# Attention stage: new place for the transpose and copy-out of the reciprocal softmax sums, and a new interleave of products with the last turns

A Trainium2 kernel in raw Bass, reviewed for correctness before it was run.

## The reference

~~~python
import jax, jax.numpy as jnp
from jax import lax
import numpy as np
D_MODEL = 1024
BATCH = 1
SEQ = 2048
DEPTH = 2
CHUNK = 64
N_MIXERS = 2
N_ATTN_LAYERS = (DEPTH + 1) // 2
N_RNN_LAYERS = DEPTH // 2
ATTN_HEADS = 16
ATTN_HEAD_DIM = D_MODEL // ATTN_HEADS
ATTN_WIDTH = ATTN_HEADS * ATTN_HEAD_DIM
Q_BLOCK = 128
RNN_WIDTH = D_MODEL
RNN_BLOCK_WIDTH = 256
RNN_BLOCKS = RNN_WIDTH // RNN_BLOCK_WIDTH
CONV_WIDTH = 4
LRU_C = 8.0
DEEPNORM_ALPHA = (2.0 * DEPTH) ** 0.25
DEEPNORM_BETA = (8.0 * DEPTH) ** -0.25
LN_EPS = 1e-5
kernel_name = "fox_rglru_deepnorm_hybrid"
def layer_norm(x, g, b):
    xf = x.astype(jnp.float32)
    mu = jnp.mean(xf, axis=-1, keepdims=True)
    var = jnp.mean(jnp.square(xf - mu), axis=-1, keepdims=True)
    y = (xf - mu) * lax.rsqrt(var + LN_EPS) * g.astype(jnp.float32) + b.astype(jnp.float32)
    return y.astype(x.dtype)
def forgetting_attention(x, w_in, b_f, w_out):
    B, S, _ = x.shape
    H, Dh = ATTN_HEADS, ATTN_HEAD_DIM
    proj = jnp.einsum("bsd,de->bse", x, w_in)
    q, k, v, gate = jnp.split(proj[..., :4 * ATTN_WIDTH], 4, axis=-1)
    f_logit = proj[..., 4 * ATTN_WIDTH:].astype(jnp.float32) + b_f.astype(jnp.float32)
    cum = jnp.cumsum(jax.nn.log_sigmoid(f_logit), axis=1).transpose(0, 2, 1)
    def heads(t):
        return t.reshape(B, S, H, Dh).transpose(0, 2, 1, 3)
    q = heads(q) * (Dh ** -0.5)
    k = heads(k)
    v = heads(v)
    outs = []
    for blk in range(S // Q_BLOCK):
        q0 = blk * Q_BLOCK
        q1 = q0 + Q_BLOCK
        s = jnp.einsum("bhqd,bhkd->bhqk", q[:, :, q0:q1], k[:, :, :q1]).astype(jnp.float32)
        s = s + cum[:, :, q0:q1, None] - cum[:, :, None, :q1]
        causal = (q0 + jnp.arange(Q_BLOCK))[:, None] >= jnp.arange(q1)[None, :]
        p = jax.nn.softmax(jnp.where(causal, s, -jnp.inf), axis=-1)
        outs.append(jnp.einsum("bhqk,bhkd->bhqd", p.astype(v.dtype), v[:, :, :q1]))
    o = jnp.concatenate(outs, axis=2).transpose(0, 2, 1, 3).reshape(B, S, ATTN_WIDTH)
    return jnp.einsum("bse,ed->bsd", o * jax.nn.silu(gate), w_out)
def rglru_block(x, w_in, conv_w, conv_b, w_a, b_a, w_i, b_i, lam, w_out):
    B, S, _ = x.shape
    proj = jnp.einsum("bsd,de->bse", x, w_in)
    u, gate = jnp.split(proj, 2, axis=-1)
    u_pad = jnp.pad(u, ((0, 0), (CONV_WIDTH - 1, 0), (0, 0)))
    u = conv_b + sum(u_pad[:, tap:tap + S] * conv_w[tap] for tap in range(CONV_WIDTH))
    ub = u.reshape(B, S, RNN_BLOCKS, RNN_BLOCK_WIDTH)
    r = jax.nn.sigmoid(jnp.einsum("bsnc,ncd->bsnd", ub, w_a).reshape(B, S, RNN_WIDTH) + b_a)
    i = jax.nn.sigmoid(jnp.einsum("bsnc,ncd->bsnd", ub, w_i).reshape(B, S, RNN_WIDTH) + b_i)
    log_a = -LRU_C * r.astype(jnp.float32) * jax.nn.softplus(-lam.astype(jnp.float32))
    a = jnp.exp(log_a)
    bterm = jnp.sqrt(-jnp.expm1(2.0 * log_a)) * (i * u).astype(jnp.float32)
    def combine(left, right):
        a1, b1 = left
        a2, b2 = right
        return a1 * a2, a2 * b1 + b2
    _, h = lax.associative_scan(combine, (a, bterm), axis=1)
    y = h.astype(x.dtype) * jax.nn.silu(gate)
    return jnp.einsum("bse,ed->bsd", y, w_out)
def setup_inputs(seed: int = 0) -> dict:
    key = jax.random.key(seed)
    ks = jax.random.split(key, 16)
    nA, nR = N_ATTN_LAYERS, N_RNN_LAYERS
    f32 = jnp.float32
    x = jax.random.normal(ks[0], (BATCH, SEQ, D_MODEL), f32)
    ln_g = 1.0 + 0.02 * jax.random.normal(ks[1], (DEPTH, D_MODEL), f32)
    ln_b = 0.02 * jax.random.normal(ks[2], (DEPTH, D_MODEL), f32)
    attn_w_in = jax.random.normal(ks[3], (nA, D_MODEL, 4 * ATTN_WIDTH + ATTN_HEADS), f32) * D_MODEL ** -0.5
    attn_b_f = jax.random.uniform(ks[4], (nA, ATTN_HEADS), f32, 1.0, 4.0)
    attn_w_out = jax.random.normal(ks[5], (nA, ATTN_WIDTH, D_MODEL), f32) * (ATTN_WIDTH ** -0.5 * DEEPNORM_BETA)
    rnn_w_in = jax.random.normal(ks[6], (nR, D_MODEL, 2 * RNN_WIDTH), f32) * D_MODEL ** -0.5
    rnn_conv_w = jax.random.normal(ks[7], (nR, CONV_WIDTH, RNN_WIDTH), f32) * CONV_WIDTH ** -0.5
    rnn_conv_b = 0.02 * jax.random.normal(ks[8], (nR, RNN_WIDTH), f32)
    rnn_w_a = jax.random.normal(ks[9], (nR, RNN_BLOCKS, RNN_BLOCK_WIDTH, RNN_BLOCK_WIDTH), f32) * RNN_BLOCK_WIDTH ** -0.5
    rnn_b_a = 0.02 * jax.random.normal(ks[10], (nR, RNN_WIDTH), f32)
    rnn_w_i = jax.random.normal(ks[11], (nR, RNN_BLOCKS, RNN_BLOCK_WIDTH, RNN_BLOCK_WIDTH), f32) * RNN_BLOCK_WIDTH ** -0.5
    rnn_b_i = 0.02 * jax.random.normal(ks[12], (nR, RNN_WIDTH), f32)
    a0 = jax.random.uniform(ks[13], (nR, RNN_WIDTH), f32, 0.9, 0.999)
    rnn_lambda = jnp.log(a0) - jnp.log1p(-a0)
    rnn_w_out = jax.random.normal(ks[14], (nR, RNN_WIDTH, D_MODEL), f32) * (RNN_WIDTH ** -0.5 * DEEPNORM_BETA)
    return {
        "x": x, "ln_g": ln_g, "ln_b": ln_b,
        "attn_w_in": attn_w_in, "attn_b_f": attn_b_f, "attn_w_out": attn_w_out,
        "rnn_w_in": rnn_w_in, "rnn_conv_w": rnn_conv_w, "rnn_conv_b": rnn_conv_b,
        "rnn_w_a": rnn_w_a, "rnn_b_a": rnn_b_a, "rnn_w_i": rnn_w_i, "rnn_b_i": rnn_b_i,
        "rnn_lambda": rnn_lambda, "rnn_w_out": rnn_w_out,
    }
def reference(x, ln_g, ln_b, attn_w_in, attn_b_f, attn_w_out, rnn_w_in, rnn_conv_w,
              rnn_conv_b, rnn_w_a, rnn_b_a, rnn_w_i, rnn_b_i, rnn_lambda, rnn_w_out):
    for layer in range(DEPTH):
        idx = layer // N_MIXERS
        if layer % N_MIXERS == 0:
            h = forgetting_attention(x, attn_w_in[idx], attn_b_f[idx], attn_w_out[idx])
        else:
            h = rglru_block(x, rnn_w_in[idx], rnn_conv_w[idx], rnn_conv_b[idx],
                            rnn_w_a[idx], rnn_b_a[idx], rnn_w_i[idx], rnn_b_i[idx],
                            rnn_lambda[idx], rnn_w_out[idx])
        x = layer_norm(DEEPNORM_ALPHA * x + h, ln_g[layer], ln_b[layer])
    return x
_drawn_inputs = setup_inputs
def setup_inputs(seed=0):
    import zlib
    import numpy as np
    out = dict(_drawn_inputs(seed))
    spreads = {}
    factors = {'rnn_conv_b': 5.87, 'rnn_b_a': 64.0, 'rnn_b_i': 55.859}
    for name, (base, spread) in spreads.items():
        noise = np.random.default_rng([zlib.crc32(name.encode()), seed]).standard_normal(out[name].shape)
        drawn = base * np.exp(spread * noise) if base else spread * noise
        out[name] = __import__('jax').numpy.asarray(drawn.astype(out[name].dtype))
    for name, factor in factors.items():
        out[name] = (out[name] * factor).astype(out[name].dtype)
    return out
~~~

## The kernel before

This version passed the check below.

Parts that the change does not touch are left out, as marked.

~~~python
import itertools
from contextlib import ExitStack
import concourse.bass as bass
from concourse import mybir
P = 128
BANK = 512
ALU = mybir.AluOpType
ACT = mybir.ActivationFunctionType
F32 = mybir.dt.float32
F32R = mybir.dt.float32r
BF16 = mybir.dt.bfloat16
AX_X = mybir.AxisListType.X
HEADS = 16
HEAD_DIM = 64
CONV_WIDTH = 4
LRU_C = 8.0
LN_EPS = 1e-5
ALPHA = (2.0 * 2) ** 0.25
STRIP = 256
MASKED = 1e30
class Alloc:
    def __init__(self, nc, ctx, stage):
        self.nc, self.ctx, self.stage = nc, ctx, stage
    def sb(self, name, shape, dt=F32):
        return self.ctx.enter_context(self.nc.sbuf_tensor(f"{self.stage}_{name}", shape, dt))
    def ps(self, name, shape, dt=F32):
        return self.ctx.enter_context(self.nc.psum_tensor(f"{self.stage}_{name}", shape, dt))
    def sem(self, name):
        return self.nc.alloc_semaphore(f"{self.stage}_{name}")
def raw(ap):
    return ap.bitcast(F32)
HELD = {}
def project(nc, stage, x, w, groups, gate_bias=None, cum=None):
# ... lines 34 to 37 left out
    ident = HELD["ident"] = HELD["memory"].enter_context(nc.sbuf_tensor("ident", [P, P], F32))
    S, D = x.shape
    KC = D // P
    ST = S // P
    NS = S // BANK
    MT = STRIP // P
    TILES = MT * NS
    RING = 4
    EARLY = 2 * TILES
    WARM = 6
    w_v = w.rearrange("(c p) f -> p c f", p=P)
    strips = [(kind, col + j * STRIP, j, dst, g) for g, (kind, col, n, dst) in enumerate(groups) for j in range(n)]
    LAST = len(strips)
    FS = [kind for kind, *_ in strips].index("rows")
    WIDE = STRIP + HEADS
    SOFT = (FS + 1) * TILES + RING
# ... lines 54 to 67 left out
    with ExitStack() as ctx:
# ... lines 69 to 178 left out
        def gpsimd(pool):
            nc.gpsimd.memset(ident[:, :], 0.0).then_inc(ident_ready, 1)
            pool.wait_ge(ident_ready, 1)
            nc.gpsimd.affine_select(out=ident[:, :], in_=ident[:, :], compare_op=ALU.not_equal, fill=1.0, base=0,
# ... lines 183 to 188 left out
            for n in range(NS):
                pool.wait_ge(f_dve, 6 * n + 7)
                for k in range(4):
                    pool.dma_start(cum[k, :, n * BANK:(n + 1) * BANK], f_out[n][k]).then_inc(f_stored, 16)
        def tensor(pe):
            pe.wait_ge(ident_ready, 2)
            def turn(t):
# ... lines 196 to 282 left out
        def scalar(act):
            def high(t):
                for b in range(2):
                    act.wait_ge(x_turned, 2 * t + b + 1)
                    nc.scalar.activation(xh[:, 4 * b:4 * b + 4, t * P:(t + 1) * P], tps[(2 * t + b) % 4][:, :, :],
                                         ACT.Copy).then_inc(high_out, 1)
            def evacuate(t):
                kind, _, _, _, g = strips[place(t)[0]]
# ... lines 291 to 296 left out
                if place(t)[0] == FS:
# ... lines 298 to 300 left out
                    nc.scalar.activation(out[:, 0], heads(wide(t, 0)), ACT.Copy)
                    nc.scalar.activation(out[:, 1], heads(wide(t, 1)), ACT.Copy).then_inc(evac_h, 1)
                    return
                nc.scalar.activation(out, source(kind, s), func, scale=scale).then_inc(evac_h, 1)
# ... lines 305 to 334 left out
        def vector(dve, behind):
            def low(t):
                for b in range(2):
                    dve.wait_ge(high_out, 2 * t + b + 1)
                    at = (slice(None), slice(4 * b, 4 * b + 4), slice(t * P, (t + 1) * P))
                    nc.vector.tensor_tensor(xl[at], tps[(2 * t + b) % 4][:, :, :], raw(xh[at]), ALU.subtract)\
                        .then_inc(low_out, 1)
            def split(strip, m, loads):
                u = strip % 2
                n = piece(strip) if m is None else piece(strip, m)
                cols = slice(0, STRIP) if m is None else slice(m * P, (m + 1) * P)
                dve.wait_ge(w_loaded[u if m is None else m], 16 * loads)
                if strip >= 2:
                    dve.wait_ge(products, tile_done(strip - 2))
# ... lines 349 to 352 left out
            def take_low(t):
                kind, _, _, _, g = strips[place(t)[0]]
                if not split_in(kind):
                    return
                scale = -HEAD_DIM ** -0.5 if kind == "split" and g == 0 else 1.0
# ... lines 358 to 375 left out
            def forget_sums(n):
# ... lines 377 to 386 left out
                nc.vector.tensor_copy(f_out[n][0].bitcast(F32R), fcum).then_inc(f_dve, 1)
                nc.vector.tensor_scalar(f_out[n][2].bitcast(F32R), fcum, -1.0, None, ALU.mult).then_inc(f_dve, 1)
                dve.wait_ge(f_dve, 6 * n + 5)
                nc.vector.tensor_tensor(f_out[n][1], fcum, f_out[n][0], ALU.subtract).then_inc(f_dve, 1)
                dve.wait_ge(f_dve, 6 * n + 6)
                nc.vector.tensor_scalar(f_out[n][3], f_out[n][1], -1.0, None, ALU.mult).then_inc(f_dve, 1)
            for t in range(4):
                low(t)
            split(0, 1, 1)
            for c in range(NS):
                for b in range(4):
# ... lines 398 to 406 left out
                    if c + 1 == NS and b == 1:
                        split(2, None, 3)
            nc.vector.memset(fo, 0.0).then_inc(f_dve, 1)
            for strip in range(2, LAST):
                if strip + 1 < LAST:
                    split(strip + 1, None, (strip + 1) // 2 + 2)
                for t in range(strip * TILES, (strip + 1) * TILES):
                    take_low(t)
# ... lines 415 to 417 left out
        HELD["project"] = {
            "programs": (sync, gpsimd, tensor, scalar, vector), "last": LAST - 1,
            "products": lambda e: e.wait_ge(products, LAST * TILES),
            "out": lambda e: e.wait_ge(evac_h, LAST * TILES),
# ... lines 422 to 427 left out
def wait(engine, sem, value):
    if not isinstance(value, int) or value > 0:
        engine.wait_ge(sem, value)
def attend(nc, stage, qs, ks, vs, gs, cum, ys):
    pa, ident = HELD.pop("project"), HELD["ident"]
    pa_sync, pa_gpsimd, pa_tensor, pa_scalar, pa_vector = pa["programs"]
    S = qs.shape[2]
    D = qs.shape[1]
    QT = S // P
    GT = QT // 2
    GW = 2 * P
    STEPS = 2 * QT
    GROUPS = 2 * GT
    PAIRS = D // HEAD_DIM // 2
    PB = BANK // P
    TENSOR_ROWS = ("TVTTSVTVV", "SVTVTTV", "SVVTVTVVTVTTVVVT", "SVVT", "SVVTVSV", "SVSVVVV", "SVVVVVSVVVVT",
                   "STVSTV", "STVSTSVTV", "SVSTTSVV", "STSVTVSVV", "STTSTVSVVVT", "SVVTSTTSVVTSVV", "SSVVTVSVVST",
                   "SVTSTSVSTVT", "SVVVSVTSVVS")
    VECTOR_ROWS = ("LLLLXL", "XLLLL", "XLL", "XL", "XX", "XLLX", "XXL", "XLX", "XLXLXL", "XLXLX", "XLXLXL",
                   "XLXLXLL", "XLXLXXL", "XLXXLX", "XLXLXLX", "XLXLLXLX")
    SCALAR_ROWS = ("HHHHE", "HHE", "HHHMHHE", "HE", "E", "MHE", "HE", "HHMHHE", "HE", "HMHHE", "MHHE", "HHHE",
                   "HMHHE", "HHHME", "HHHE", "HHHEHM")
    n_chunks = [(s % QT) // PB + 1 for s in range(STEPS)]
    first = [sum(n_chunks[:s]) for s in range(STEPS)]
    CH = sum(n_chunks)
    ROWS = 4
    TURN_LAG = 3
    SKIP = 3
    SB, TB = 2, 4
    HG = GT // 2
    LAG = 4
    AR = LAG + 2
    ALL = GROUPS * PAIRS
    assert CH % SB == 0 and CH % TB == 0 and GROUPS % 4 == 0
    def chunks_before(it, s):
        return it * CH + first[s] if s >= 0 else it * CH - CH + first[s + STEPS]
    def width(s, j):
        return min(BANK, (s % QT + 1) * P - j * BANK)
    with ExitStack() as ctx:
        a = Alloc(nc, ctx, stage)
        q1, q2, k1, k2, val, probs, halves = ({} for _ in range(7))
        def rows(t, name, k, dt=F32R):
            t[k] = a.sb(f"{name}{k}", [P, S], dt)
        def values(k):
            val[k] = a.sb(f"val{k}", [P, QT, P], F32R)
        def turned_rows(k):
            halves[k] = a.sb(f"turned{k}", [P, 2, QT, GW], F32R)
        rows(q1, "q1_", 0)
        rows(q2, "q2_", 0)
        rows(k1, "k1_", 0)
        rows(probs, "probs", 0, F32)
        rows(k1, "k1_", 1)
        rows(k2, "k2_", 1)
        values(1)
        rows(probs, "probs", 1, F32)
        rows(q1, "q1_", 1)
        rows(q2, "q2_", 1)
        turned_rows(0)
        rows(k2, "k2_", 0)
        values(0)
        turned_rows(1)
        for k in range(2, ROWS):
            rows(probs, "probs", k, F32)
        gate = a.sb("gate", [HEAD_DIM, 4, GW])
        low_sum = a.sb("low_sum", [HEAD_DIM, 2, GW])
        scale = a.sb("scale", [HEAD_DIM, 2, HG, GW])
        att = a.sb("att", [HEAD_DIM, AR + 2, GW])
        y = a.sb("y", [HEAD_DIM, GW])
        yh = a.sb("yh", [HEAD_DIM, 2, GW], F32R)
        yl = a.sb("yl", [HEAD_DIM, 2, GW], F32R)
        rden_rows = a.sb("rden_rows", [2 * HG, 2, P])
        a.sb("free", [P, P])
        mask = a.sb("mask", [P, BANK])
        least = a.sb("least", [P, ROWS, PB])
        den = a.sb("den", [P, 2, 2 * HG])
        rden = a.sb("rden", [P, 2, 2 * HG])
        sps = [a.ps(f"sps{i}", [P, BANK]) for i in range(SB)]
        tps = [a.ps(f"tps{i}", [P, PB, P]) for i in range(TB)]
        ops = [a.ps(f"ops{i}", [P, 2, GW]) for i in range(2)]
        inverse_sums = nc.dram_tensor("inverse_sums", (2, HG * GW), F32, kind="Internal").ap()
        def result(n):
            if n < ALL - LAG:
                return yh[:, n % 2, :], yl[:, n % 2, :]
            return scale[:, n // HG % 2, n % HG, :].bitcast(F32R), gate[:, n % 4, :].bitcast(F32R)
        waited = a.sem("waited")
        const_ready = a.sem("const_ready")
        ones_ready = [a.sem(f"ones_ready{i}") for i in range(2)]
        head_loaded = [a.sem(f"head_loaded{i}") for i in range(2)]
        val_loaded = [a.sem(f"val_loaded{i}") for i in range(2)]
        first_rows = [a.sem(f"first_rows{i}") for i in range(S // BANK)]
        first_val = [a.sem(f"first_val{i}") for i in range(S // BANK)]
        gate_loaded = [a.sem(f"gate_loaded{i}") for i in range(4)]
        y_stored = [a.sem(f"y_stored{i}") for i in range(2)]
        scored = a.sem("scored")
        scores_out = a.sem("scores_out")
        probs_ready = a.sem("probs_ready")
        turned = a.sem("turned")
        high_out = a.sem("high_out")
        low_out = a.sem("low_out")
        weighed = a.sem("weighed")
        rden_ready = a.sem("rden_ready")
        rden_turned = a.sem("rden_turned")
        rden_out = a.sem("rden_out")
        rden_stored = a.sem("rden_stored")
        scale_loaded = [a.sem(f"scale_loaded{i}") for i in range(2)]
        moved = a.sem("moved")
        joined = a.sem("joined")
        summed = a.sem("summed")
        scaled = a.sem("scaled")
        gated = a.sem("gated")
        y_ready = a.sem("y_ready")
        def sync(sp, behind):
            def head_rows(h):
                return slice(h * HEAD_DIM, (h + 1) * HEAD_DIM) if isinstance(h, int) else bass.ds(h * HEAD_DIM, HEAD_DIM)
            def load_first_head(q):
                lo, hi, A = slice(0, HEAD_DIM), slice(HEAD_DIM, P), HEAD_DIM
                if q == 0:
                    pa["weights"](sp)
                    pa["forget"](sp)
                    pa["stored"](sp, 12)
                    pa["strip"](sp, pa["last"] - 1)
                for c in range(q, q + 1):
                    at = slice(c * BANK, (c + 1) * BANK)
# ... lines 551 to 556 left out
                    for dst, k in ((q2[0][A + 2:A + 4, at], 2), (k2[0][A:A + 2, at], 0)):
                        sp.dma_start(raw(dst), cum[k:k + 2, 0:1, at].rearrange("k h s -> (k h) s"))\
                            .then_inc(first_rows[c], 16)
                    sp.dma_start(raw(val[0][:, c * PB:(c + 1) * PB, :]),
                                 vs[at, 0:1, :].rearrange("(t p) h e -> p t (h e)", p=P)).then_inc(first_val[c], 16)
            def load_head(it, hp, pieces=range(9)):
                h = 2 * it + hp
                rows = head_rows(h)
                one = bass.ds(h, 1) if not isinstance(h, int) else slice(h, h + 1)
                if 0 in pieces:
                    wait(sp, scored, chunks_before(it, QT * (hp + 1)) - CH if hp == 0 else it * CH)
                    wait(sp, weighed, it * GROUPS - GT if hp == 0 else it * GROUPS)
                    sp.sem_inc(waited, 1)
                lo, hi = slice(0, HEAD_DIM), slice(HEAD_DIM, P)
                A = HEAD_DIM
                for n, (dst, src) in enumerate(((q1[hp][lo, :], qs[0, rows, :]), (q1[hp][hi, :], qs[0, rows, :]),
# ... lines 573 to 575 left out
                                 (k2[hp][A:A + 2, :], cum[0:2, one, :].rearrange("k h s -> (k h) s")))):
                    if n not in pieces:
                        continue
                    if n == 6 and hp and isinstance(it, int) and it == 0:
# ... lines 580 to 584 left out
            def load_gate(n):
                h, c = n // GT, n % GT * GW
                wait(sp, gated, 2 * (n - 3))
                sp.dma_start(gate[:, n % 4, :], gs[head_rows(h), c:c + GW]).then_inc(gate_loaded[n % 4], 16)
            def store_rden(f):
                sp.wait_ge(rden_out, f + 1)
                sp.dma_start(inverse_sums[f % 2].rearrange("(e p) -> e p", p=P), rden_rows[:, f % 2, :])\
                    .then_inc(rden_stored, 16)
            def load_scale(f):
                wait(sp, gated, 2 * HG * (f - 1))
                sp.wait_ge(rden_stored, 16 * (f + 1))
                sp.dma_start(scale[:, f % 2, :, :].rearrange("p g s -> p (g s)"),
                             inverse_sums[f % 2].partition_broadcast(HEAD_DIM)).then_inc(scale_loaded[f % 2], 16)
            def store_y(n):
                h, c = n // GT, n % GT * GW
                sp.wait_ge(y_ready, n + 1)
                for l, t in enumerate(result(n)):
                    sp.dma_start(ys[l, head_rows(h), c:c + GW], raw(t)).then_inc(y_stored[n % 2], 16)
            pa_sync(sp, lambda q: load_first_head(q) if q < S // BANK else None)
            pa["products"](sp)
            load_gate(0)
            load_gate(1)
            load_head(0, 1)
            pa["stored"](sp, pa["last"] + 1)
            for n in range(ALL):
                if n + 2 < ALL - LAG + 2:
                    load_gate(n + 2)
                if n == 0:
                    store_rden(0)
                    load_scale(0)
                if n % HG == HG - 2 and n + 2 < ALL:
                    store_rden(n // HG + 1)
                if n % HG == HG - 1 and n + 1 < ALL:
                    load_scale(n // HG + 1)
                store_y(n)
                if n == ALL - LAG - 1:
                    for m in range(ALL - LAG + 2, ALL):
                        load_gate(m)
                behind(n)
                ahead = n + LAG + 1
                part = ahead % GT
                if part < 3 and ahead % GROUPS < GT and ahead < ALL:
                    load_head(ahead // GROUPS, 1, range(3 * part, 3 * part + 3))
                if part < 3 and ahead % GROUPS >= GT and ahead // GROUPS + 1 < PAIRS:
                    load_head(ahead // GROUPS + 1, 0, range(3 * part, 3 * part + 3))
        def gpsimd(pool):
            pa_gpsimd(pool)
# ... lines 632 to 651 left out
            def finish(n):
                b, f = n % 2, n // HG
                pool.wait_ge(gate_loaded[n % 4], 16 * (n // 4 + 1))
                pool.wait_ge(scale_loaded[f % 2], 16 * (f // 2 + 1))
                nc.gpsimd.tensor_tensor(gate[:, n % 4, :], scale[:, f % 2, n % HG, :], gate[:, n % 4, :], ALU.mult)\
                    .then_inc(scaled, 1)
                wait(pool, y_stored[b], 32 * (n // 2))
                wait(pool, scaled, n + 1)
                wait(pool, summed, n + 1)
                wait(pool, y_ready, n)
                nc.gpsimd.tensor_tensor(yh[:, b, :], att[:, n % AR, :], gate[:, n % 4, :], ALU.mult).then_inc(gated, 1)
                nc.gpsimd.tensor_tensor(y[:, :], att[:, n % AR, :], gate[:, n % 4, :], ALU.mult).then_inc(gated, 1)
                wait(pool, gated, 2 * n + 2)
                nc.gpsimd.tensor_tensor(yl[:, b, :], y[:, :], raw(yh[:, b, :]), ALU.subtract).then_inc(y_ready, 1)
            for n in range(ALL):
                add_halves(n)
                if n >= LAG:
                    finish(n - LAG)
        def tensor(pe):
            pa_tensor(pe)
            def score(it, s, j):
                hp, i = s // QT, s % QT
                if isinstance(it, int) and it == 0 and hp == 0:
                    if i % PB == 0 and j == 0:
                        pe.wait_ge(first_rows[i // PB], 128)
                elif i == 0 and j == 0:
                    wait(pe, head_loaded[hp], 128 * (it + hp))
                c = first[s] + j
                w = width(s, j)
                out = sps[c % SB][:, 0:w]
                wait(pe, scores_out, it * CH + c - SB + 1)
                keys = slice(j * BANK, j * BANK + w)
                K = HEAD_DIM + 4
                nc.tensor.matmul(out, q1[hp][:, i * P:(i + 1) * P], k1[hp][:, keys], start=True, stop=False)
                nc.tensor.matmul(out, q2[hp][0:K, i * P:(i + 1) * P], k2[hp][0:K, keys], start=False, stop=True)\
                    .then_inc(scored, 1)
            def turn(it, s, j):
                if j == 0:
                    wait(pe, probs_ready, it * STEPS + s + 1)
                c = first[s] + j
                wait(pe, low_out, it * CH + c - TB + 1)
                if it == 0 and c == 0:
                    pa["out"](pe)
                for k in range(width(s, j) // P):
                    t0 = (j * PB + k) * P
                    mm = nc.tensor.transpose(tps[c % TB][:, k, :], probs[s % ROWS][:, t0:t0 + P], ident[:, :])
                mm.then_inc(turned, 1)
            def weigh(it, g, lo, hi):
                hp, gh, b = g // GT, g % GT, g % 2
                KT = 2 * gh + 2
                if lo == 0:
                    if isinstance(it, int) and it == 0 and hp == 0:
                        if gh % 2 == 0:
                            pe.wait_ge(first_val[gh // 2], 16)
                    elif gh == 0:
                        wait(pe, val_loaded[hp], 16 * (it + hp))
                    wait(pe, low_out, it * CH + first[2 * g + 1] + n_chunks[2 * g + 1])
                    wait(pe, moved, 2 * (it * GROUPS + g - 1))
                    if g % HG == HG - 1:
                        wait(pe, rden_out, (it * GROUPS + g) // HG + 1)
                for kt in range(lo, hi):
                    c0 = P if kt == KT - 1 else 0
                    mm = nc.tensor.matmul(ops[b][:, :, c0:GW], val[hp][:, kt, :], halves[b][:, :, kt, c0:GW],
                                          start=(kt == 0), stop=(kt == KT - 1))
                if hi == KT:
                    mm.then_inc(weighed, 1)
                    if g % HG == HG - 2:
                        f = (it * GROUPS + g) // HG
                        wait(pe, rden_ready, f + 1)
                        wait(pe, moved, 2 * (it * GROUPS + g))
                        nc.tensor.transpose(ops[1 - b][0:2 * HG, 0, 0:P], rden[:, f % 2, :], ident[:, :]).then_inc(rden_turned, 1)
            def chunk_stream():
                for it in range(PAIRS):
                    for s in range(STEPS):
                        for j in range(n_chunks[s]):
                            yield it, s, j
            def value_stream():
                for it in range(PAIRS):
                    for g in range(GROUPS):
                        for kt in range(2 * (g % GT) + 2):
                            yield it, g, kt, kt + 1
            scores, turns, products = chunk_stream(), chunk_stream(), value_stream()
            turns_behind = sum(n_chunks[QT - TURN_LAG:QT])
            products_behind = sum((g + 1) * (1 if g == GT - 3 else 2) for g in range(GT - 3, GT))
            for head in range(2 * PAIRS):
                for row in TENSOR_ROWS:
                    for kind in row:
                        if kind == "S":
                            score(*next(scores))
                        elif kind == "T":
                            if turns_behind:
                                turns_behind -= 1
                            else:
                                turn(*next(turns))
                        else:
                            if products_behind:
                                products_behind -= 1
                            else:
                                weigh(*next(products))
            beside_turn = (GT - 1, GT // 2, GT // 2)
            for s, spread in zip(range(QT - TURN_LAG, QT), beside_turn):
                for j in range(n_chunks[s]):
                    turn(*next(turns))
                    for _ in range(spread * j // n_chunks[s], spread * (j + 1) // n_chunks[s]):
                        weigh(*next(products))
            for unit in products:
                weigh(*unit)
        def scalar(act, beside):
            pa_scalar(act)
            pa["products"](act)
            def exps(it, s):
                i, g = s % QT, s // 2
                w = (i + 1) * P
                wait(act, scores_out, it * CH + first[s] + n_chunks[s])
                f = (it * GROUPS + g) // HG
                wait(act, rden_ready, f - 1)
                nc.scalar.activation(probs[s % ROWS][:, 0:w], probs[s % ROWS][:, 0:w], ACT.Exp,
                                     bias=least[:, s % ROWS, n_chunks[s] - 1:n_chunks[s]], scale=-1.0,
                                     accum_out=den[:, f % 2, s % (2 * HG):s % (2 * HG) + 1]).then_inc(probs_ready, 1)
            def high(it, s, j):
                i, g = s % QT, s // 2
                if j == 0:
                    wait(act, weighed, it * GROUPS + g - 1)
                c, n = first[s] + j, width(s, j) // P
                wait(act, turned, it * CH + c + 1)
                nc.scalar.activation(halves[g % 2][:, 0, j * PB:j * PB + n, i % 2 * P:(i % 2 + 1) * P],
                                     tps[c % TB][:, 0:n, :], ACT.Copy).then_inc(high_out, 1)
            def move(it, g):
                n, b = it * GROUPS + g, g % 2
                act.wait_ge(weighed, n + 1)
                if n == 0:
                    pa["stored"](act, pa["last"] + 1)
                if n % HG == HG - 2:
                    f = n // HG
                    act.wait_ge(rden_turned, f + 1)
                    wait(act, rden_stored, 16 * (f - 1))
                    nc.scalar.activation(rden_rows[:, f % 2, :], ops[1 - b][0:2 * HG, 0, 0:P], ACT.Copy).then_inc(rden_out, 1)
                wait(act, summed, n - 1)
                wait(act, gated, 2 * (n - AR + 1))
                slot, extra = n % AR, AR + n % 2
                nc.scalar.activation(att[:, slot:extra + 1:extra - slot, :], ops[b][0:HEAD_DIM, :, :], ACT.Copy)\
                    .then_inc(moved, 1)
                nc.scalar.activation(low_sum[:, b, :], ops[b][HEAD_DIM:P, 0, :], ACT.Copy).then_inc(moved, 1)
            def step(it, s, begun):
                def at(d, run):
                    n = s - d
                    if n >= 0 and n < STEPS:
                        run(it, n)
                    elif n < 0 and begun:
                        run(it - 1, n + STEPS)
                at(TURN_LAG, lambda t, n: [high(t, n, j) for j in range(n_chunks[n])])
                at(1, exps)
                if (s - TURN_LAG) % 2 == 0:
                    at(TURN_LAG + 3, lambda t, n: move(t, n // 2))
            def copies():
                for it in range(PAIRS):
                    for s in range(STEPS):
                        for j in range(n_chunks[s]):
                            yield it, s, j
            copied = copies()
            exponents = ((it, s) for it in range(PAIRS) for s in range(STEPS))
            results = ((it, g) for it in range(PAIRS) for g in range(GROUPS))
            copies_behind, exps_behind, moves_behind = sum(n_chunks[QT - TURN_LAG:QT]), 1, 3
            for _ in range(2 * PAIRS):
                for row in SCALAR_ROWS:
                    for kind in row:
                        if kind == "H":
                            if copies_behind:
                                copies_behind -= 1
                            else:
                                high(*next(copied))
                        elif kind == "E":
                            if exps_behind:
                                exps_behind -= 1
                            else:
# ... lines 827 to 835 left out
        def vector(dve, beside):
# ... lines 837 to 845 left out
            def take(it, s, j):
# ... lines 847 to 852 left out
                out, scores, found = probs[s % ROWS][:, j * BANK:j * BANK + w], sps[c % SB][:, 0:w], least[:, s % ROWS, j:j + 1]
                before = least[:, s % ROWS, j - 1:j] if j else None
                if j + 1 == n_chunks[s]:
                    nc.vector.tensor_tensor_reduce(out, scores, mask[:, BANK - w:], 1.0, before if j else 3 * MASKED,
                                                   ALU.add, ALU.min, found).then_inc(scores_out, 1)
# ... lines 858 to 860 left out
            def low(it, s, j):
                i, g = s % QT, s // 2
                c, n = first[s] + j, width(s, j) // P
                wait(dve, high_out, it * CH + c + 1)
                high_, low_ = (halves[g % 2][:, l, j * PB:j * PB + n, i % 2 * P:(i % 2 + 1) * P] for l in range(2))
                nc.vector.tensor_tensor(low_, tps[c % TB][:, 0:n, :], raw(high_), ALU.subtract)\
                    .then_inc(low_out, 1)
            def chunk_stream():
                for it in range(PAIRS):
                    for s in range(STEPS):
                        for j in range(n_chunks[s]):
                            yield it, s, j
            taken, turned_chunks = chunk_stream(), chunk_stream()
            lows_behind = [sum(n_chunks[QT - TURN_LAG:QT])]
            def invert(it, g):
                f = (it * GROUPS + g) // HG
                if g % HG == HG - 1:
                    wait(dve, probs_ready, it * STEPS + 2 * g + 2)
                    wait(dve, rden_turned, f - 1)
                    nc.vector.reciprocal(rden[:, f % 2, :], den[:, f % 2, :]).then_inc(rden_ready, 1)
            def finish(n):
                f = n // HG
                dve.wait_ge(y_ready, n)
                dve.wait_ge(gate_loaded[n % 4], 16 * (n // 4 + 1))
                dve.wait_ge(scale_loaded[f % 2], 16 * (f // 2 + 1))
                nc.vector.tensor_tensor(gate[:, n % 4, :], scale[:, f % 2, n % HG, :], gate[:, n % 4, :], ALU.mult)\
                    .then_inc(scaled, 1)
                dve.wait_ge(scaled, n + 1)
# ... lines 889 to 894 left out
            def step(it, s, begun):
                def at(d, run):
# ... lines 897 to 899 left out
                    elif n < 0 and begun:
                        run(it - 1, n + STEPS)
                turns = n_chunks[s - TURN_LAG] if s - TURN_LAG < STEPS else 0
                row = VECTOR_ROWS[s % QT] if s < STEPS else "L" * turns
                for k, kind in enumerate(row):
# ... lines 905 to 910 left out
                    else:
                        low(*next(turned_chunks))
                if not row and s % 2 == 1:
                    at(2, lambda t, n: invert(t, n // 2))
            for s in range(STEPS):
# ... lines 916 to 919 left out
            for s in range(STEPS, STEPS + 3 + TURN_LAG):
                step(PAIRS - 1, s, False)
                beside(s)
            for n in range(ALL - LAG, ALL):
                finish(n)
        HELD["attend"] = {
            "programs": (sync, gpsimd, tensor, scalar, vector),
            "scored": lambda e: e.wait_ge(scored, (PAIRS - 1) * CH + first[QT]),
            "last_scored": lambda e: e.wait_ge(scored, PAIRS * CH),
# ... lines 929 to 931 left out
            "low_out": lambda e: e.wait_ge(low_out, PAIRS * CH),
            "moved": lambda e: (e.wait_ge(moved, 2 * ALL), e.wait_ge(rden_out, ALL // HG)),
            "stored": lambda e, n: [e.wait_ge(y_stored[b], 32 * ((n - b) // 2 + 1)) for b in range(2)],
            "groups": ALL, "half": GT,
        }
def merge(nc, stage, ys, w_out, x, ln_g, ln_b, out):
    HELD["merge"] = (ys, w_out, x, ln_g, ln_b)
def recur(nc, stage, us, gs, conv_w, conv_b, w_a, b_a, w_i, b_i, lam, w_out, x1, ln_g, ln_b, out):
    w_in = HELD.pop("w_in")
    ys0, w_out0, x0, ln_g0, ln_b0 = HELD.pop("merge")
    at, ident = HELD.pop("attend"), HELD["ident"]
    at_sync, at_gpsimd, at_tensor, at_scalar, at_vector = at["programs"]
    GROUPS = at["groups"]
    S, D = x1.shape
    ys1 = nc.dram_tensor("y_gated", (2, D, S), F32, kind="Internal").ap()
    KC, ST = D // P, S // P
    NC = S // BANK
    BLOCKS = w_a.shape[0]
    CT = 2
    STEPS = BLOCKS * NC
    STRIPS = 4 * BLOCKS
    TILES = STRIPS * NC
    RING = 4
    HALO = CONV_WIDTH - 1
    NPAR = CONV_WIDTH + 4
    KT = D // P
    EARLY = 2 * NC
    LATE = TILES - 2 * NC
    DH = D // BANK
    YW = 2 * P
    WP = 4
    CP = KC // WP
    KEPT = ST // 2
    FIRST = 3
# ... lines 966 to 1003 left out
    with ExitStack() as ctx:
# ... lines 1005 to 1048 left out
        def gps(k, t):
            return banks[2 + k][:, t, :]
        def tps(k):
            return gps(k // 2, k % 2).rearrange("p (c t) -> p c t", c=4)
        def m_psum(r, n):
# ... lines 1054 to 1459 left out
        TAP, CB, BA, BI, LAM = 0, CONV_WIDTH, CONV_WIDTH + 1, CONV_WIDTH + 2, CONV_WIDTH + 3
        T_ABS, T_EXP, T_ONE, T_LN, T_DIFF, T_SAME, T_REC, T_SP = range(8)
        @block.scalar
        def _(act):
            def weights_high(r, c):
                act.wait_ge(m_loaded[c // CP], 16 * CP * (r + 1))
                nc.scalar.activation(m_block(r, xh, c), m_block(r, xl_raw, c), ACT.Copy).then_inc(m_high, 1)
            def deviation(r, n):
                act.wait_ge(stat, (ST * r + n + 1) * (DH + 2))
                nc.scalar.activation(rstd[:, n % 2, 0:1], mean_var[:, n % 2, 1:2], ACT.Sqrt).then_inc(rooted_rows, 1)
            def high(t):
                for b in range(2):
                    act.wait_ge(x_turned, 2 * t + b + 1)
                    nc.scalar.activation(chunk(xh, t // 4)[:, 4 * b:4 * b + 4, t % 4 * P:(t % 4 + 1) * P],
                                         tps((2 * t + b) % 4), ACT.Copy).then_inc(high_out, 1)
            def evacuate(t):
                strip, _ = place(t)
# ... lines 1477 to 1566 left out
        def _(dve):
# ... lines 1568 to 1572 left out
            T = lambda k: tiny[:, k, :]
# ... lines 1574 to 1631 left out
            def low(t):
                for b in range(2):
                    dve.wait_ge(high_out, 2 * t + b + 1)
                    high_, low_ = (chunk(x, t // 4)[:, 4 * b:4 * b + 4, t % 4 * P:(t % 4 + 1) * P] for x in (xh, xl))
                    nc.vector.tensor_tensor(low_, tps((2 * t + b) % 4), raw(high_), ALU.subtract).then_inc(low_out, 1)
            def split(load, hi, lo, landed):
                dve.wait_ge(w_loaded, 16 * landed)
# ... lines 1639 to 1695 left out
            def parameters():
# ... lines 1697 to 1705 left out
                own(nc.vector.tensor_tensor(T(T_SP), T(T_SP), T(T_REC), ALU.add))
                nc.vector.tensor_scalar(decay[:, :], T(T_SP), LRU_C, None, ALU.mult).then_inc(decay_ready, 1)
                nc.vector.tensor_scalar(ndecay[:, :], T(T_SP), -LRU_C, None, ALU.mult).then_inc(decay_ready, 1)
            def beside(s):
                if s == 2 * ST + 4:
# ... lines 1711 to 1715 left out
            for n in range(ST):
# ... lines 1717 to 1728 left out
                if n == RING + 1:
                    dve.wait_ge(par_act, 2)
                    nc.vector.tensor_scalar(T(T_ONE), T(T_EXP), 1.0, None, ALU.add).then_inc(par_ready, 1)
                    dve.wait_ge(par_ready, 2)
                for t in turns_after.get(n, ()):
# ... lines 1734 to 1788 left out
_INS = ["x", "ln_g", "ln_b", "attn_w_in", "attn_b_f", "attn_w_out", "rnn_w_in", "rnn_conv_w", "rnn_conv_b",
        "rnn_w_a", "rnn_b_a", "rnn_w_i", "rnn_b_i", "rnn_lambda", "rnn_w_out"]
def build(nc, t, out):
    _, S, D = t["x"].shape
    x = t["x"].rearrange("b s d -> (b s) d")
    out = out.rearrange("b s d -> (b s) d")
    def dram(name, shape):
        return nc.dram_tensor(name, shape, F32, kind="Internal").ap()
# ... lines 1797 to 1809 left out
def kernel(**inputs):
# ... lines 1811 to 1816 left out
    for name in _INS:
        v = _np.ascontiguousarray(inputs[name])
        arrays[f"in_{name}"] = v
        args[name] = nc.dram_tensor(f"in_{name}", v.shape, _mybir.dt.from_np(v.dtype), kind="ExternalInput").ap()
    out = nc.dram_tensor("out", inputs["x"].shape, F32, kind="ExternalOutput").ap()
# ... lines 1822 to 1825 left out
~~~

## The change

Every four groups, the reciprocal row sums are transposed on TensorE and copied to SBUF on their way to the scale tiles. They used to borrow the idle `ops` bank, which made every fourth group's products wait for ScalarE's copy. The change puts all but the last of these transposes into the unused fourth slot of a `tps` bank, beside a chunk that fills only the first slot, and ScalarE copies the sums just before that chunk's own copy. The last set keeps the old route because no later chunk can carry it, and the tail's products are spread again around the final turns.

~~~diff
--- before.py
+++ after.py
@@ -504,8 +504,11 @@
         sps = [a.ps(f"sps{i}", [P, BANK]) for i in range(SB)]
         tps = [a.ps(f"tps{i}", [P, PB, P]) for i in range(TB)]
         ops = [a.ps(f"ops{i}", [P, 2, GW]) for i in range(2)]
         inverse_sums = nc.dram_tensor("inverse_sums", (2, HG * GW), F32, kind="Internal").ap()
+        def sums_of(it, s, j):
+            n = it * STEPS + s
+            return n // (2 * HG) - 1 if n and s % (2 * HG) == 0 and j == n_chunks[s] - 1 else None
         def result(n):
             if n < ALL - LAG:
                 return yh[:, n % 2, :], yl[:, n % 2, :]
             return scale[:, n // HG % 2, n % HG, :].bitcast(F32R), gate[:, n % 4, :].bitcast(F32R)
@@ -691,8 +694,12 @@
                 c = first[s] + j
                 wait(pe, low_out, it * CH + c - TB + 1)
                 if it == 0 and c == 0:
                     pa["out"](pe)
+                f = sums_of(it, s, j)
+                if f is not None:
+                    wait(pe, rden_ready, f + 1)
+                    nc.tensor.transpose(tps[c % TB][0:2 * HG, PB - 1, :], rden[:, f % 2, :], ident[:, :]).then_inc(rden_turned, 1)
                 for k in range(width(s, j) // P):
                     t0 = (j * PB + k) * P
                     mm = nc.tensor.transpose(tps[c % TB][:, k, :], probs[s % ROWS][:, t0:t0 + P], ident[:, :])
                 mm.then_inc(turned, 1)
@@ -706,17 +713,17 @@
                     elif gh == 0:
                         wait(pe, val_loaded[hp], 16 * (it + hp))
                     wait(pe, low_out, it * CH + first[2 * g + 1] + n_chunks[2 * g + 1])
                     wait(pe, moved, 2 * (it * GROUPS + g - 1))
-                    if g % HG == HG - 1:
-                        wait(pe, rden_out, (it * GROUPS + g) // HG + 1)
+                    if it * GROUPS + g == ALL - 1:
+                        wait(pe, rden_out, ALL // HG)
                 for kt in range(lo, hi):
                     c0 = P if kt == KT - 1 else 0
                     mm = nc.tensor.matmul(ops[b][:, :, c0:GW], val[hp][:, kt, :], halves[b][:, :, kt, c0:GW],
                                           start=(kt == 0), stop=(kt == KT - 1))
                 if hi == KT:
                     mm.then_inc(weighed, 1)
-                    if g % HG == HG - 2:
+                    if it * GROUPS + g == ALL - 2:
                         f = (it * GROUPS + g) // HG
                         wait(pe, rden_ready, f + 1)
                         wait(pe, moved, 2 * (it * GROUPS + g))
                         nc.tensor.transpose(ops[1 - b][0:2 * HG, 0, 0:P], rden[:, f % 2, :], ident[:, :]).then_inc(rden_turned, 1)
@@ -747,13 +754,14 @@
                             if products_behind:
                                 products_behind -= 1
                             else:
                                 weigh(*next(products))
-            beside_turn = (GT - 1, GT // 2, GT // 2)
+            beside_turn = (GT - 2, GT - 1, GT - 1)
             for s, spread in zip(range(QT - TURN_LAG, QT), beside_turn):
-                for j in range(n_chunks[s]):
+                n = n_chunks[s] - 1
+                for j in range(n + 1):
                     turn(*next(turns))
-                    for _ in range(spread * j // n_chunks[s], spread * (j + 1) // n_chunks[s]):
+                    for _ in range(spread * max(j - 1, 0) // n, spread * j // n):
                         weigh(*next(products))
             for unit in products:
                 weigh(*unit)
         def scalar(act, beside):
@@ -772,17 +780,22 @@
                 i, g = s % QT, s // 2
                 if j == 0:
                     wait(act, weighed, it * GROUPS + g - 1)
                 c, n = first[s] + j, width(s, j) // P
+                f = sums_of(it, s, j)
+                if f is not None:
+                    wait(act, rden_turned, f + 1)
+                    wait(act, rden_stored, 16 * (f - 1))
+                    nc.scalar.activation(rden_rows[:, f % 2, :], tps[c % TB][0:2 * HG, PB - 1, :], ACT.Copy).then_inc(rden_out, 1)
                 wait(act, turned, it * CH + c + 1)
                 nc.scalar.activation(halves[g % 2][:, 0, j * PB:j * PB + n, i % 2 * P:(i % 2 + 1) * P],
                                      tps[c % TB][:, 0:n, :], ACT.Copy).then_inc(high_out, 1)
             def move(it, g):
                 n, b = it * GROUPS + g, g % 2
                 act.wait_ge(weighed, n + 1)
                 if n == 0:
                     pa["stored"](act, pa["last"] + 1)
-                if n % HG == HG - 2:
+                if n == ALL - 2:
                     f = n // HG
                     act.wait_ge(rden_turned, f + 1)
                     wait(act, rden_stored, 16 * (f - 1))
                     nc.scalar.activation(rden_rows[:, f % 2, :], ops[1 - b][0:2 * HG, 0, 0:P], ACT.Copy).then_inc(rden_out, 1)
~~~

## The check

The check is the build for the chip, then a run in the instruction-level simulator with its race detector on. The run must end, and the outputs must be finite and agree with the reference within bounds. The ways it can end:

A. it passes
B. a data race: two accesses to the same memory (SBUF, PSUM or DRAM) that nothing orders, a PSUM bank conflict among them
C. a semaphore race: a wait that different increments can meet, or an increment or clear that is not ordered with a wait and can change what the wait sees
D. deadlock or hang: instructions wait on each other for ever, whether the build finds the cycle, the simulator stops, or the run times out
E. NaN or inf turns up in an output or on the way
F. wrong values: finite, but they differ from the reference by more than the check allows
G. a read of memory that was never written or still holds another tile's data, or an access out of bounds
H. the build refuses the kernel: no space, an operand or instruction that the hardware rules do not allow, or a check of the builder such as low-precision accumulation
I. the chip stops the program with an error

## The review, before the run

Numbers: QT=16, STEPS=32, CH=80, HG=4, GROUPS=16, PAIRS=8, ALL=128, TB=4.

**Least trusted: the `tps` bank shared by the sums and the chunk.**
- TensorE issues `nc.tensor.transpose(tps[c % TB][0:2 * HG, PB - 1, :], rden[:, f % 2, :], ...)`, which increments `rden_turned`. With no wait between, it then issues `nc.tensor.transpose(tps[c % TB][:, k, :], probs...)` into the same bank.
- ScalarE does `wait(act, rden_turned, f + 1)` and reads `tps[c % TB][0:2 * HG, PB - 1, :]`. Its `wait(act, turned, it * CH + c + 1)` comes only after that read.
- For f=0 the chunk is (8,2), c=14, bank 2. ScalarE may read partitions 0-7 of slot 3 while TensorE writes partitions 0-127 of slot 0. For f=1, c=40 and the bank is 0.
- The bytes are disjoint, but bank and quadrant are the same. The Trainium skill's PSUM page says a TensorE write and a ScalarE read on one bank and quadrant collide even at disjoint columns, and asks for ordering by bank.
- For f=0 no other semaphore orders the pair. `low_out` guards only the bank's earlier use, and `rden_out` no longer holds TensorE except for group 127.
- The old route was ordered: the next group waited for `rden_out` before touching that `ops` bank.
- ScalarE often arrives late: high 40 stands in its row 5, while turn 40 is in TensorE's row 2. It would hide the conflict only from a check of actual overlap or of bytes.

**Slot and data.** `sums_of` picks s%8==0 and the last chunk. There s%16 is 0 or 8 and the width is 128, so slot 3 is free. Safe.

**Counts.** n=8…248 gives f=0…30 and the `ALL - 2` branch gives f=31. So `rden_turned` and `rden_out` each reach 32, which `HELD["attend"]["moved"]` expects. Safe.

**Reuse of `rden`.** `invert` waits for `rden_turned` ≥ f-1, so the transpose of f-2 has finished. Safe.

**Reuse of `rden_rows`.** ScalarE waits for `rden_stored` ≥ 16(f-1). Sync completes each store in `load_scale` before issuing the next, so partial counts do not mix. Safe.

**Bank reuse after the sums.** The sums copy precedes `high` on ScalarE, then comes `low`, and `low_out` lets TensorE back in at c+4. Safe.

**Deadlock, even f.** Turn 14 is in TensorE row 11 and needs `invert` from VectorE step 9. Even at the end of that step, only takes ≤17 and lows ≤8 precede it, and these need earlier scores and turns. Safe.

**Deadlock, odd f.** Turn 40 ends TensorE row 2 of the next head. VectorE row 1 needs at most lows ≤36 and take 41, all earlier on TensorE. `probs_ready` 16 comes from ScalarE row 0. Safe.

**Moves and sync.** Move n waits for finish n-6, whose scale set is already copied: move 8h+2 needs set 2h-1 (row 5), and move 8h+6 needs set 2h (row 11). Sync blocks in `store_rden` no longer than these. Safe.

**Tail.** 36 products remain. Spreads 6, 7, 7 finish group 125 after turn 31 and group 126 after turn 39.
- High 32 needs `weighed` 126, which does not depend on high 32.
- Group 126 starts with lows ≤31 and `moved` 250.
- Its final transpose needs `moved` 252 and `rden_ready` 32. Both are reachable, since move 125 follows high 35 and the last `invert` follows low 32.
- Group 127 waits for `rden_out` 32. Safe.

**Shapes and numerics.** The transpose has the same operands, F32 type and 8×128 result as before, and every byte read has been written. Safe.

Everything closes except the bank order.

A 20%, B 73%, C 1%, D 3%, E 0.5%, F 1%, G 0.5%, H 0.5%, I 0.5%.

Forecast: B.

## The result

The version failed with a data race.

~~~text
PsumBankConflict: PSUM bank conflict (core 0): Activation READ(at_tps2) and the earlier PE WRITE(at_tps2) both use PSUM bank 4, partitions 0-31, and nothing orders them: the earlier instruction is PE instruction #4092 and engine Activation is only synchronized with PE instructions through #4091. Two engines may not access one 2048-byte PSUM bank within the same 32-partition quadrant at the same time, reads included and whether or not their bytes overlap (here partitions 0-127 on PE and 0-7 on Activation): the bank is one single-ported RAM per partition and the hardware does not arbitrate. On trn2 the NEFF runs to completion and NRT reports TRAINIUM_NC_ERROR_TYPE_PSUM_COLLISION (NRT_EXEC_COMPLETED_WITH_ERR, code 1004), a colliding read can return corrupted data and a colliding Activation or DVE write is mostly dropped; measured for every pairing of a PE write, an Activation read or write and a DVE read or write in one block, clean across quadrants and across banks. Order the two with a semaphore wait, or put them on different banks. (neuron-cc's scheduler fences such pairs, in a pass concourse does not run; Tile serializes the accesses to each PSUM bank.)
Prior Instruction I-8819 :  PE Matmult out=[dt.float32@at_tps2_set:[[512, 128], [1, 128]]] in=[dt.float32@ident_set:[[128, 128], [1, 128]], dt.float32@at_probs0_set+1024:[[2048, 128], [1, 128]]] start_tensor_calc=True stop_tensor_calc=True is_transpose=True tile_size=(128, 128) tile_position=(0, 0)  update:S[at_turned]++1
Current Instruction I-19669 : ACT Activation wait:S[at_rden_turned]>=1 out=[dt.float32@at_rden_rows_set:[[256, 8], [1, 128]]] in=[dt.float32@at_tps2_set+384:[[512, 8], [1, 128]], 0, 1, 0] func=ActivationFunctionType.Copy  update:S[at_rden_out]++1
~~~

## The repair

A later version passed the same check. Against the failing version:

~~~diff
--- before.py
+++ after.py
@@ -775,24 +775,24 @@
                 wait(act, rden_ready, f - 1)
                 nc.scalar.activation(probs[s % ROWS][:, 0:w], probs[s % ROWS][:, 0:w], ACT.Exp,
                                      bias=least[:, s % ROWS, n_chunks[s] - 1:n_chunks[s]], scale=-1.0,
                                      accum_out=den[:, f % 2, s % (2 * HG):s % (2 * HG) + 1]).then_inc(probs_ready, 1)
             def high(it, s, j):
                 i, g = s % QT, s // 2
                 if j == 0:
                     wait(act, weighed, it * GROUPS + g - 1)
                 c, n = first[s] + j, width(s, j) // P
+                wait(act, turned, it * CH + c + 1)
                 f = sums_of(it, s, j)
                 if f is not None:
                     wait(act, rden_turned, f + 1)
                     wait(act, rden_stored, 16 * (f - 1))
                     nc.scalar.activation(rden_rows[:, f % 2, :], tps[c % TB][0:2 * HG, PB - 1, :], ACT.Copy).then_inc(rden_out, 1)
-                wait(act, turned, it * CH + c + 1)
                 nc.scalar.activation(halves[g % 2][:, 0, j * PB:j * PB + n, i % 2 * P:(i % 2 + 1) * P],
                                      tps[c % TB][:, 0:n, :], ACT.Copy).then_inc(high_out, 1)
             def move(it, g):
                 n, b = it * GROUPS + g, g % 2
                 act.wait_ge(weighed, n + 1)
                 if n == 0:
                     pa["stored"](act, pa["last"] + 1)
                 if n == ALL - 2:
                     f = n // HG
~~~

## Which parts matter

Each of these was run through the same check:

- only the part of the repair at lines 784 to 784 (from `f = sums_of(it, s, j)`) of the failing version: passed the check
- only the part of the repair at lines 789 to 789 (from `wait(act, turned, it * CH + c + 1)`) of the failing version: failed with a data race ("PsumBankConflict: PSUM bank conflict (core 0): PE WRITE(at_tps3) and the earlier Activation READ(at_tps3) both use PSUM bank 5, partitions 0-31, and nothing orders them: the earlier instruction is Activation instruction #211 and engine PE is only synchronized with Activation instructions through #208. Two engines may not access one 2048-byte PSUM bank within the same 32-partition quadrant at the same time, reads included and whether or not their bytes overlap (here partitions 0-127 on Activation and 0-127 on PE): the bank is one single-ported RAM per par")

## Why

The fault lies in `high`, in the order of two waits. In the failing version ScalarE runs `wait(act, rden_turned, f + 1)`, copies the sums out of `tps[c % TB][0:2 * HG, PB - 1, :]`, and only then runs `wait(act, turned, it * CH + c + 1)`.

On TensorE, `turn` issues the transpose of the sums with `.then_inc(rden_turned, 1)`. Right behind it comes the transpose of the chunk into `tps[c % TB][:, k, :]`, the same bank, with no wait between the two. `rden_turned` therefore covers the first of these writes and says nothing about the second.

The message fits the first set exactly.
- f=0 belongs to n=8, so it=0 and s=8. Its last chunk is j=2.
- `first[8]` is 4·1 + 4·2 = 12, so c=14 and c % 4 = 2, which is `at_tps2`.
- The chunk's source starts at t0 = (2·4 + 0)·128 = 1024 in `probs[8 % 4]`, printed as `at_probs0_set+1024`. Its width is 128, so there is a single transpose, and that one carries `update:S[at_turned]++1`.
- The sums sit in slot 3, at 3·128 = 384, printed as `at_tps2_set+384` over 8 partitions. The read waits for `S[at_rden_turned]>=1`.

The message says Activation is synchronized through #4091, while the chunk's transpose is #4092. In code order the instruction just before it is the transpose of the sums. The bytes are disjoint, but both accesses touch bank 4, partitions 0-31, so the checker reports a bank conflict. It calls the PE write the earlier one: the missing order is what is reported, and the message does not say that the two overlapped in time.

The route used before was ordered. The transpose went into `ops[1 - b]`, and the next group waited on `rden_out` before its first matmul into that bank. The change keeps that wait only for the last group, and puts a TensorE write to the same bank directly behind the new transpose.

The repair moves `wait(act, turned, it * CH + c + 1)` ahead of the sums copy. `turned` rises once per chunk, on the chunk's last transpose, so for c=14 the value 15 means that both TensorE writes to the bank are done.

The other direction was already closed. The next chunk in that bank, c+4, waits for `low_out` ≥ it·CH + c + 1. The `low` behind that count waits for this chunk's `high_out`, and ScalarE issues that copy after the sums copy. TensorE waits for nothing new before the chunk's transpose, so the hoisted wait adds no cycle, and the repaired version ran to the end.

This is a cure: a real semaphore now orders the two engines. The runs of parts separate the lines. The inserted wait at line 784 alone passed. Deleting the old wait at line 789 alone failed: nothing then orders the ordinary chunk copy after its transposes, and the tool reports a conflict on `at_tps3` with partitions 0-127 on both engines. Once line 784 stands, the old wait is a duplicate and its deletion is tidying.

The repair leaves `sums_of`, the `ALL - 1` and `ALL - 2` conditions and the new `beside_turn` spreads as they were, so none of them had to change for the check to pass.

The check stopped at f=0. By the code, the even sets from f=2 to f=30 take the same path, but no message shows them. With `turned` awaited first, `wait(act, rden_turned, f + 1)` looks redundant, because TensorE issues the sums first; removing it was not run.

## On a chip

It could do harm: the PSUM page of the Trainium skill measured a TensorE write against a ScalarE read on one bank and quadrant, even at disjoint columns, as a collision that ends with status 1004 and mostly corrupts the read. By the code, corrupted sums in `rden_rows` would go on into the scale tiles and the attention output. Whether the two accesses meet in time depends on when ScalarE reaches the copy, and nothing shown settles that.

## The review in hindsight

The review was right on the letter and on the place. The deciding step was to set the two engines' orders side by side: TensorE writes the sums and then the chunk into one bank with "no wait between", while ScalarE's `turned` wait "comes only after that read". It then applied the rule by bank and quadrant instead of stopping at the disjoint slots, and named c=14 in bank 2 of `tps` (`at_tps2`, PSUM bank 4 in the message) for f=0, which is the pair that the tool printed.

For the reported pair, it also kept apart a late arrival of ScalarE and an order made by a semaphore: "That is timing, not order." The report bears this out, since the write is named as the earlier access and is still unordered. The deadlock and tail sections, closed as safe, agree with the repaired version, which keeps those lines and passed.

## What to carry to other kernels

When a small result is placed in the free part of a PSUM bank that another result also uses, check the order by bank and quadrant, not by bytes. Check that a semaphore orders the read against each TensorE write to that bank and quadrant, on one side or the other: the reader waits for the write, or TensorE waits for the read before it writes. A semaphore raised by the first of two back-to-back writes does not cover the second. When data moves to another bank, write down which wait protected the old place and find the wait that does the same work in the new one.
